# A change to a kernel

A Trainium2 kernel in raw Bass. Each change is traced through the code before it is run; then its result is given, and at the end why.

## The inputs

From the reference program:

~~~python
D_MODEL = 1024
BATCH = 1
SEQ = 1024
DEPTH = 1
DEC_BATCH = 1
DEC_SEQ = 64
PAST_LEN = 2048
CHUNK = 64
HEAD_DIM = 64
N_HEADS_A = 8
N_IDX_HEADS = 8
IDX_DIM = 64
TOPK_MAX = 256
N_HEADS_B = 8
N_KV_B = 2
GROUP_B = N_HEADS_B // N_KV_B
WINDOW = 128
WINDOW_CHUNKS = WINDOW // CHUNK
NUM_BUCKETS = 32
MAX_DISTANCE = 1024
D_FF = 4 * D_MODEL
EPS = 1e-6
Q_BLOCK = 128
NEG_INF = -1e30
WIDTH_A = N_HEADS_A * HEAD_DIM
WIDTH_B = N_HEADS_B * HEAD_DIM
SPLITS = (WIDTH_A, HEAD_DIM, HEAD_DIM, N_IDX_HEADS * IDX_DIM, IDX_DIM, N_IDX_HEADS,
          WIDTH_B, N_KV_B * HEAD_DIM, N_KV_B * HEAD_DIM, D_MODEL, D_MODEL)
IN_COLS = sum(SPLITS)
kernel_name = 'hybrid_stream_dsa_swa_step'
_drawn_inputs = setup_inputs
def setup_inputs(seed: int = 0) -> dict:
    key = jax.random.key(seed)
    ks = jax.random.split(key, 24)
    f32 = jnp.float32
    def nrm(k, shape, s):
        return jax.random.normal(k, shape, f32) * s
    w_c = min(WINDOW, PAST_LEN)
    return {
        'x_prompt': nrm(ks[0], (BATCH, SEQ, D_MODEL), 1.0),
        'x_sample': nrm(ks[1], (DEC_BATCH, DEC_SEQ, D_MODEL), 1.0),
        'cache_k_a': nrm(ks[2], (DEPTH, DEC_BATCH, PAST_LEN, HEAD_DIM), 1.0),
        'cache_v_a': nrm(ks[3], (DEPTH, DEC_BATCH, PAST_LEN, HEAD_DIM), 1.0),
        'cache_kidx': nrm(ks[4], (DEPTH, DEC_BATCH, PAST_LEN, IDX_DIM), 1.0),
        'cache_k_win': nrm(ks[5], (DEPTH, DEC_BATCH, w_c, N_KV_B, HEAD_DIM), 1.0),
        'cache_v_win': nrm(ks[6], (DEPTH, DEC_BATCH, w_c, N_KV_B, HEAD_DIM), 1.0),
        'c_prompt': nrm(ks[7], (BATCH, D_MODEL), 1.0),
        'c_sample': nrm(ks[8], (DEC_BATCH, D_MODEL), 1.0),
        'w_ada': nrm(ks[9], (DEPTH, D_MODEL, 6 * D_MODEL), 0.5 * D_MODEL ** -0.5),
        'b_ada': nrm(ks[10], (DEPTH, 6 * D_MODEL), 0.02),
        'g_norm1': 1.0 + nrm(ks[11], (DEPTH, D_MODEL), 0.05),
        'w_in': nrm(ks[12], (DEPTH, D_MODEL, IN_COLS), D_MODEL ** -0.5),
        'w_oa': nrm(ks[13], (DEPTH, WIDTH_A, D_MODEL), WIDTH_A ** -0.5),
        'w_ob': nrm(ks[14], (DEPTH, WIDTH_B, D_MODEL), WIDTH_B ** -0.5),
        'w_out': nrm(ks[15], (DEPTH, D_MODEL, D_MODEL), D_MODEL ** -0.5),
        'sinks': nrm(ks[16], (DEPTH, N_HEADS_B), 1.0),
        'rel_table': nrm(ks[17], (NUM_BUCKETS, N_HEADS_A + N_HEADS_B), 0.5),
        'g_norm2': 1.0 + nrm(ks[18], (DEPTH, D_MODEL), 0.05),
        'w_up': nrm(ks[19], (DEPTH, D_MODEL, D_FF), D_MODEL ** -0.5),
        'w_down': nrm(ks[20], (DEPTH, D_FF, D_MODEL), D_FF ** -0.5),
        'g_final': 1.0 + nrm(ks[21], (D_MODEL,), 0.05),
    }
def setup_inputs(seed=0):
    import zlib
    import numpy as np
    out = dict(_drawn_inputs(seed))
    spreads = {}
    factors = {'cache_k_a': 3.769,
     'cache_v_a': 3.176,
     'cache_kidx': 3.468,
     'sinks': 22.651,
     'rel_table': 4.677}
    for name, (base, spread) in spreads.items():
        noise = np.random.default_rng([zlib.crc32(name.encode()), seed]).standard_normal(out[name].shape)
        drawn = base * np.exp(spread * noise) if base else spread * noise
        out[name] = jnp.asarray(drawn.astype(out[name].dtype))
    for name, factor in factors.items():
        out[name] = (out[name] * factor).astype(out[name].dtype)
    return out
~~~

## The kernel

This version passes the check below. Parts that the changes do not touch are left out, as marked.

~~~python
from contextlib import ExitStack, contextmanager
import concourse.bass as bass
from concourse import mybir
F32 = mybir.dt.float32
F32R = mybir.dt.float32r
I32 = mybir.dt.int32
ALU = mybir.AluOpType
ACT = mybir.ActivationFunctionType
AX = mybir.AxisListType.X
P = 128
DM = 1024
SEQ = 1024
# ... lines 13 to 30 left out
ACTW = KT * TOK
# ... lines 32 to 75 left out
def attention_units():
    units = []
    for br in "ab":
        for pair in range(4):
            heads = [2 * pair, 2 * pair + 1]
            if br == "a":
# ... lines 82 to 85 left out
            for lanes, i in plan:
                w = P * (i + 1) if br == "a" else (P if i == 0 else 2 * P)
                units.append(dict(br=br, pair=pair, heads=lanes, lanes=len(lanes), blk=i, w=w))
            units.append(dict(br=br, pair=pair, heads=heads, lanes=1, blk=None, w=SKEYS if br == "a" else 3 * CHUNK))
    piece = group = 0
    weighs = [0, 0]
    for n, u in enumerate(units + [None] * 4):
        if u:
            u["n"] = n
            u["pieces"] = []
            for c0 in range(0, u["w"], 1024):
                u["pieces"].append((piece, c0, min(1024, u["w"] - c0)))
                piece += 1
            tiles = [(lane, kb) for lane in range(u["lanes"]) for kb in range(-(-u["w"] // P))]
            u["groups"] = []
            for k0 in range(0, len(tiles), 4):
                u["groups"].append((group, weighs[group % 2], tiles[k0:k0 + 4]))
                weighs[group % 2] += 1
                group += 1
        for m, last in enumerate(units[k] if 0 <= k < len(units) else None for k in (n - 2, n - 3, n - 4)):
# ... lines 106 to 108 left out
    return units
def hybrid_step(nc, x_prompt, x_sample, cache_k_a, cache_v_a, cache_kidx, cache_k_win, cache_v_win,
# ... lines 111 to 114 left out
    with ExitStack() as ctx:
        ARENA, ARENA_AT = 53200, 16512
        ctx.enter_context(nc.sbuf_tensor("arena", [P, ARENA], F32))
        def at(name, shape, dt, off):
            size = 1
            for s in shape[1:]:
                size *= s
            assert off + size <= ARENA, name
            return nc.alloc_sbuf_tensor_at(name, shape, dt, offset=ARENA_AT + 4 * off)
        A, B, C = 0, 2 * ACTW, 4 * ACTW
# ... lines 125 to 130 left out
        def keep(name, shape, dt=F32):
            size = 1
            for s in shape[1:]:
                size *= s
            t = at(name, shape, dt, small[0])
            small[0] += -(-size // 8) * 8
            return t
        ident = keep("ident", [P, P])
        swap = keep("swap", [P, P])
        swap_r = keep("swap_r", [P, P], F32R)
        diag_r = keep("diag_r", [P, P], F32R)
        z_out_at = small[0]
        z_out = keep("z_out", [P, 2, TOK])
        modT = keep("modT", [P, 48, 2])
        gain1 = keep("gain1", [P, KT, 2])
        gain2 = keep("gain2", [P, KT, 2])
        vecT = keep("vecT", [P, 80])
        sig_c = keep("sig_c", [P, 16])
        siluT = keep("siluT", [P, 16])
        w_tok = keep("w_tok", [P, NT, 8])
        row_sq = keep("row_sq", [P, NT])
        row_rstd = keep("row_rstd", [P, NT])
        key_bits = keep("key_bits", [P, NSEL], I32)
        bit = keep("bit", [P, 1], I32)
        cand = keep("cand", [P, NSEL], I32)
        flip = keep("flip", [P, NSEL], I32)
        thresh = keep("thresh", [P, NSEL], I32)
        count = keep("count", [P, NSEL])
        accept = keep("accept", [P, NSEL], I32)
        need = keep("need", [P, NSEL])
        key_low = keep("key_low", [P, NSEL], I32)
# ... lines 162 to 173 stand in the diff
        nsink_pair = keep("nsink_pair", [P, 4])
        ada_w = [at(f"ada_w{s}", [P, KT, 512], F32, B + 4096 * s) for s in range(2)]
        xT_out = [at(f"xT_out{s}", [P, KT, P], F32, B + 10240 + 1024 * s) for s in range(2)]
        h_f = [at(f"h_f{s}", [P, KT, P], F32, B + (12288, 14480)[s]) for s in range(2)]
        x_sq = at("x_sq", [P, DM], F32, B + 13312)
        vec_rows = at("vec_rows", [80, P], F32, B + 14336)
        table_sb = at("table_sb", [NBUCKETS, 16], F32, B + 14464)
        onehot = at("onehot", [NBUCKETS, RELS], F32, B + 14480)
        bias_rows = at("bias_rows", [16, RELS], F32, A)
        mod_rows = at("mod_rows", [2, 6 * DM], F32, C)
        x_tok = [at(f"x_tok{s}", [P, DM], F32, x_at) for s, x_at in
                 enumerate((C + 6144, C + 7168, B + 8192, B + 9216, z_out_at, z_out_at + 1024))]
        h_hi = at("h_hi", [P, KT, TOK], F32R, A)
        h_lo = at("h_lo", [P, KT, TOK], F32R, A + ACTW)
# ... lines 188 to 204 left out
        count_dump = at("count_dump", [P, SEL_W], F32, B)
        sign_dump = [at(f"sign_dump{s}", [P, SKEYS], F32, B + 12480 - s * SKEYS) for s in range(2)]
        kA_hi = at("kA_hi", [P, TOK], F32R, A)
        kA_lo = at("kA_lo", [P, TOK], F32R, A + 1088)
        kv_tok = at("kv_tok", [P, NT, P], F32, A + 2176)
        vb_tok = at("vb_tok", [P, NT, P], F32, A + 3328)
        cacheV = at("cacheV", [P, 16, HD], F32, A + 4480)
        biasA = [at(f"biasA{s}", [P, SEQ], F32, A + 5504 + 1024 * s) for s in range(2)]
        q_raw = at("q_raw", [P, TOK], F32, A + 7552)
        q_hl = [at(f"q_hl{s}", [P, TOK], F32R, (A + 8640, A + 9728, W + 3264, W + 4352, A + 4480, A + 5568)[s])
# ... lines 215 to 220 stand in the diff
        y_tok = [at(f"y_tok{s}", [P, NT, P], F32, (A + 16192, W + 2112, A + 1152)[s]) for s in range(3)]
        y_hi = [at(f"y{b}_hi", [P, 4, TOK], F32R, B + ACTW * n) for n, b in enumerate("AB")]
        y_lo = [at(f"y{b}_lo", [P, 4, TOK], F32R, B + ACTW * n + 4352) for n, b in enumerate("AB")]
        kAS_hi = at("kAS_hi", [P, PAST], F32R, B + ACTW)
        kAS_lo = at("kAS_lo", [P, PAST], F32R, B + ACTW + 2048)
        biasS = at("biasS", [P, SKEYS], F32, B + ACTW + 4096)
        tok_raw = [at(f"tok_raw{m}", [P, TOK], F32, (B + 7424, A + 8640, A + 9728, A + 10816)[m]) for m in range(4)]
        kA_raw = at("kA_raw", [P, TOK], F32, B + 6336)
        cacheA = at("cacheA", [P, 16, 2, HD], F32, B + 14912)
        kidx_tok = at("kidx_tok", [P, NT, P], F32, B + 3136)
# ... lines 231 to 236 left out
        biasBS = at("biasBS", [P, 4, 3 * CHUNK], F32, A)
        vwin = at("vwin", [P, P], F32, A + 768)
        kwin_d = at("kwin_d", [P, 2, 2, HD], F32, A + 896)
        kB_raw = at("kB_raw", [P, 2, TOK], F32, A + 4480)
        m_hi = at("m_hi", [P, KT, TOK], F32R, A)
        m_lo = at("m_lo", [P, KT, TOK], F32R, A + ACTW)
# ... lines 243 to 251 left out
        rstd_b = at("rstd_b", [P, TOK], F32, A + 3264)
        h2_n = at("h2_n", [P, 2, TOK], F32, A + 4352)
        h2_f = at("h2_f", [P, 2, TOK], F32, A + 6528)
        ones = at("ones", [P, P], F32, A + 8704)
        u_hi = at("u_hi", [P, 4, TOK], F32R, A)
        u_lo = at("u_lo", [P, 4, TOK], F32R, A + 4352)
        u_relu = at("u_relu", [P, 2, 368], F32, A + 8832)
        u_sq = at("u_sq", [P, 2, 368], F32, A + 9568)
        g_fin = at("g_fin", [P, DM], F32, A + 11016)
        y_sq = [at(f"y_sq{s}", [P, DM], F32, A + (12040, 15144)[s]) for s in range(2)]
        y_out = [at(f"y_out{s}", [P, DM], F32, A + 13064 + 1024 * s) for s in range(2)]
        fin_sq = at("fin_sq", [P, NT], F32, A + 15112)
        fin_rstd = at("fin_rstd", [P, NT], F32, A + 15128)
        psum = ctx.enter_context(nc.psum_tensor("psum", [P, 8, 512], F32))
        psum_w = psum[:, :, :].rearrange("p b c -> p (b c)")
        def bank(b, n=512, rows=slice(0, P)):
            return psum_w[rows, 512 * b:512 * b + n]
        zT = nc.dram_tensor("zT_scratch", (NTILE * P, TOK), F32, kind="Internal")
        xTd = nc.dram_tensor("xT_scratch", (DM, TOK), F32, kind="Internal")
        relF = nc.dram_tensor("rel_bias_scratch", (16, RELS), F32, kind="Internal")
        names = {}
        def sem(name):
            if name not in names:
                names[name] = ctx.enter_context(nc.semaphore(name))
            return names[name]
        block = ctx.enter_context(nc.Block())
        units = attention_units()
        NU = len(units)
        starts = [u["n"] + 1 for u in units if u["blk"] is None]
# ... lines 281 to 293 stand in the diff
            blk = min(n, P)
            return ap.rearrange("p (b c) -> p b c", c=blk)[:, :, ::-1]
        def blocks(ap, n):
            return ap.rearrange("p (b c) -> p b c", c=min(n, P))
        def pair_slot(pair):
            return 0 if pair % 2 == 0 else (1 if pair < 4 else 2)
        def q_slot(hh):
            return 2 * pair_slot(hh // 2) + hh % 2
        def through(n):
            return units[n - 1]["pieces"][-1][0] + 1
# ... lines 304 to 309 left out
        def sel_cols(n):
            if n < NSEL - 1:
                return slice(SEL_OFF[SEL_BLOCKS[n]], SEL_OFF[SEL_BLOCKS[n]] + P * (SEL_BLOCKS[n] + 1)), slice(0, P)
            return slice(SEL_SAMPLE, SEL_SAMPLE + SKEYS), slice(0, DEC)
        @block.sync
        def _(sp):
            jobs = Count()
            raw_in = sem("raw_in0"), sem("raw_in1")
            def twice(dst, make_src, signal):
                for half in range(2):
                    sp.dma_start(dst(slice(64 * half, 64 * half + 64)), make_src(half)).then_inc(signal, 16)
# ... lines 321 to 384 left out
            twice(lambda r: kI_raw[r, :], lambda half: bass.AP(zT, T_KI * P * TOK, [[TOK, HD], [1, TOK]]), sem("kI_in"))
            for half in range(2):
                sp.dma_start(cacheI[:, :, half, :], cache_kidx[0, 0].rearrange("(t p) d -> p t d", p=P))\
# ... lines 388 to 394 left out
            for n, b in enumerate(SEL_BLOCKS + [NBLK]):
# ... lines 396 to 398 left out
                twice(lambda r: qI_raw[r, :, 0:w],
                      lambda half: bass.AP(zT, T_QI * P * TOK + b * P, [[TOK, HD], [HD * TOK, 8], [1, w]]), sem("qI_in"))
# ... lines 401 to 406 left out
            twice(lambda r: kA_raw[r, :], lambda half: bass.AP(zT, T_KV * P * TOK, [[TOK, HD], [1, TOK]]), sem("kA_in"))
            for half in range(2):
                sp.dma_start(cacheA[:, :, half, :], cache_k_a[0, 0].rearrange("(t p) d -> p t d", p=P))\
# ... lines 410 to 418 left out
            def load_q(hh):
# ... lines 420 to 422 left out
                twice(lambda r: q_raw[r, :], lambda half: bass.AP(zT, row * TOK, [[TOK, HD], [1, TOK]]), sem("q_in"))
            def load_bias(pair):
                for half in range(2):
                    hh = 2 * pair + half
                    if pair:
                        sp.wait_ge(sem("biased"), starts[pair - 1] + (8, 12)[half])
                    sp.dma_start(biasA[half][:, :], bass.AP(relF, hh * RELS + REL0 - (SEQ - P) - (P - 1), [[1, P], [1, SEQ]]))\
                        .then_inc(sem(f"biasA_in{half}"), 16)
                if pair:
                    sp.wait_ge(sem("biased"), starts[pair])
                twice(lambda r: biasS[r, :],
                      lambda half: bass.AP(relF, (2 * pair + half) * RELS + REL0 - PAST - (DEC - 1), [[1, DEC], [1, SKEYS]]),
# ... lines 435 to 456 left out
            sp.wait_ge(sem("y_done"), NA)
            for half in range(2):
                r = slice(64 * half, 64 * half + 64)
                sp.dma_start(kwin_d[:, :, half, :], cache_k_win[0, 0]).then_inc(sem("kwin_in"), 16)
                sp.dma_start(kB_raw[r, :, :], bass.AP(zT, T_KB * P * TOK, [[TOK, HD], [HD * TOK, 2], [1, TOK]]))\
                    .then_inc(sem("kB_in"), 16)
                sp.dma_start(biasBS[r, :, :], bass.AP(relF, (8 + half) * RELS + REL0 - P - (DEC - 1),
# ... lines 464 to 476 left out
            for g, _ in units[NA - 1]["turn"]:
# ... lines 478 to 514 left out
        def _(pl):
# ... lines 516 to 554 left out
            for hh in range(16):
# ... lines 556 to 560 left out
                if hh % 2 == 1:
                    pair = hh // 2
                    if pair >= 2:
                        pl.wait_ge(sem("piece_made"), through(starts[pair - 1]))
                    for half in range(2):
                        pl.tensor_copy(q_pair[pair_slot(pair)][:, 64 * half:64 * half + 64],
                                       q_hl[q_slot(hh - 1 + half)][:, 0:DEC].bitcast(F32)).then_inc(sem("q_pair_done"), 1)
# ... lines 568 to 572 left out
        def _(pe):
# ... lines 574 to 590 left out
            def project(trips, after=None):
                with loop(pe, trips, dict(per)) as i:
                    for u in range(2):
                        start_job()
                        for g, (c0, n) in enumerate(GROUPS):
                            group_product(u, KT, range(KT), slice(0, P), h_hi, h_lo, range(KT), c0, n, 3 * u + g, first=(g == 0))
# ... lines 597 to 602 left out
            for m in range(5):
                ins = pe.matmul(bank(m, n_rel, slice(0, 16)), table_sb[:, :], onehot[:, n_rel * m:n_rel * (m + 1)],
# ... lines 605 to 610 left out
            def ada(n, in_count, slot):
                pe.wait_ge(sem(f"ada_in{slot}"), in_count)
                pe.wait_ge(sem("ada_out"), n)
                for k in range(KT):
                    ins = pe.matmul(bank(6 + slot, 512, slice(0, 2)), siluT[:, k::KT], ada_w[slot][:, k, :],
# ... lines 616 to 715 left out
            for m in range(4):
# ... lines 717 to 720 left out
                for t in range(NT):
                    n = P if t < NBLK else DEC
                    ins = pe.transpose(bank(b0, 1152, slice(0, n))[:, t * P:t * P + P], tok_raw[m][:, t * P:t * P + n], ident[:, :])
                ins.then_inc(sem("tok_turned"), 1)
            for name, v in (("tok_done", 4), ("kA_lo_done", 1), ("kAS_lo_done", 2), ("mask_ready", 1), ("cacheV_in", 16)):
                pe.wait_ge(sem(name), v)
            def logits(u):
                pair = u["pair"] + 4 * (u["br"] == "b")
                if u["blk"] is None:
                    pe.wait_ge(sem("q_pair_done"), 2 * (pair + 1))
                    queries = [q_pair[pair_slot(pair)][:, :]]
                else:
                    q0 = TOK - P - P * u["blk"]
                    hh = [8 * (u["br"] == "b") + h for h in u["heads"]]
                    pe.wait_ge(sem("q_split"), hh[-1] + 1)
# ... lines 736 to 744 stand in the diff
                                 for cc in range(0, w, 512)]
                    elif u["br"] == "a":
                        for cc in range(0, w, 512):
                            n, k0 = min(512, w - cc), c0 + cc
                            parts.append((cc, n, kAS_hi[:, k0:k0 + n], kAS_lo[:, k0:k0 + n]) if k0 < PAST
                                         else (cc, n, kA_hi[:, SEQ:TOK], kA_lo[:, SEQ:TOK]))
                    elif u["blk"] is not None:
                        k0 = max(0, u["blk"] - 1) * P
                        parts = [(0, w, kB_hi[:, g, k0:k0 + w], kB_lo[:, g, k0:k0 + w])]
                    else:
                        parts = [(0, P, kBS_hi[:, g, :], kBS_lo[:, g, :]),
# ... lines 756 to 762 stand in the diff
                            pe.matmul(out, q, khi, start=True, stop=False)
                            ins = pe.matmul(out, q, klo, start=False, stop=not (masked or diag))
                            if masked:
                                m0 = (SEL_SAMPLE if u["blk"] is None else SEL_OFF[u["blk"]]) + c0 + cc
                                ins = pe.matmul(out, swap_r[:, :], selmask[:, m0:m0 + n], start=False, stop=True)
                            if diag:
                                ins = pe.matmul(psum_w[:, out0 + w - P:out0 + w], swap_r[:, :], diag_r[:, :],
                                                start=False, stop=True)
                    ins.then_inc(sem("piece_made"), 1)
            def values(u, kb):
                own = u["w"] - P * kb < P
                if u["br"] == "a":
                    tok = kv_tok[:, kb if u["blk"] is not None else NBLK, HD:P]
                    return tok[0:DEC] if own else (tok if u["blk"] is not None else cacheV[:, kb, :])
                g = u["pair"] // 2
                c = slice(g * HD, g * HD + HD)
                if u["blk"] is not None:
                    return vb_tok[:, max(0, u["blk"] - 1) + kb, c]
                return vb_tok[0:DEC, NBLK, c] if own else vwin[:, c]
            def turn_probs(u, g, tiles):
                s, k = g % 2, g // 2
# ... lines 784 to 790 stand in the diff
                s, k = g % 2, g // 2
                pe.wait_ge(sem(f"turn_read{s}"), k + 1)
                last = -(-u["w"] // P) - 1
                for m, (lane, kb) in enumerate(tiles):
                    n = min(P, u["w"] - P * kb)
                    ins = pe.matmul(bank(6 + u["n"] % 2)[:, HD * lane:HD * lane + HD], probT[s][0:n, m * P:m * P + P],
                                    values(u, kb), start=(kb == 0), stop=(kb == last))
                ins.then_inc(sem(f"probT_used{s}"), 1)
            def turn_outputs(pair, part):
                pe.wait_ge(sem("y_done"), starts[pair + 1])
                for g, tl in units[starts[pair + 1] - 1]["turn"][part:part + 1]:
# ... lines 802 to 807 left out
            def weigh_all(u):
                groups = u["groups"]
                if u["n"] >= 2:
                    pe.wait_ge(sem("y_done"), u["n"] - 1)
                for k, (g, before, tiles) in enumerate(groups):
                    weigh(u, g, before, tiles)
                    if k + 2 < len(groups):
                        turn_probs(u, groups[k + 2][0], groups[k + 2][2])
            logits(units[0])
            logits(units[1])
            for u in units:
                n = u["n"]
# ... lines 820 to 829 stand in the diff
                    turn_outputs(pair, part)
                if n + 1 == NA:
                    pe.wait_ge(sem("kwin_in"), 32)
                    pe.wait_ge(sem("piece_biased"), through(NA))
                    for g in range(2):
                        ins = pe.transpose(bank(0)[:, g * P:g * P + P], kwin_d[:, g, :, :].rearrange("p a d -> p (a d)"), ident[:, :])
                    ins.then_inc(sem("kwin_turned"), 1)
                    pe.wait_ge(sem("kB_lo_done"), 2)
# ... lines 838 to 843 stand in the diff
            for g, _ in units[NU - 1]["turn"]:
                pe.wait_ge(sem(f"turn_read{g % 2}"), g // 2 + 1)
            per_mix = {jobs: 2, uses: 12}
            with loop(pe, 4, per_mix):
                for u in range(2):
                    start_job()
                    for g, (c0, n) in enumerate(GROUPS):
                        for br in range(2):
                            group_product(u, KT, range(4 * br, 4 * br + 4), slice(0, P), y_hi[br], y_lo[br], range(4),
                                          c0, n, 2 * g + br, first=(g == 0 and br == 0))
            with loop(pe, 4, dict(per)):
                for u in range(2):
                    start_job()
                    for g, (c0, n) in enumerate(GROUPS):
                        if u == 0:
                            pe.wait_ge(sem("mixed"), 6 + 22 + g)
                        group_product(u, KT, range(KT), slice(0, P), m_hi, m_lo, range(KT), c0, n, 3 * u + g, first=(g == 0))
# ... lines 861 to 868 left out
            with loop(pe, 8, {jobs: 8, uses: 36, u_made: 12}):
                for d in range(4):
                    start_job()
                    for g, (c0, n) in enumerate(GROUPS):
                        group_product(d % 2, KT, range(KT), slice(0, P), h2_hi, h2_lo, range(KT), c0, n, 3 * (d % 2) + g,
                                      first=(g == 0))
                for d in range(4):
                    start_job()
                    for q in range(2):
                        for g, (c0, n) in enumerate(GROUPS):
                            if d == 0 and q == 0:
                                pe.wait_ge(sem("u_done"), u_made.n + (10 + g))
                            group_product(d % 2, 4, range(4), slice(q * P, q * P + P), u_hi, u_lo, range(4),
                                          c0, n, 3 * q + g, first=(q == 0 and g == 0))
            pe.wait_ge(sem("bank_free"), uses.n + NBANK)
            for t in range(NT):
# ... lines 885 to 887 left out
                for k in range(KT):
                    ins = pe.transpose(bank(2 * (t % 4), 1024, slice(0, n))[:, k * P:k * P + P], xT[:, k, t * P:t * P + n], ident[:, :])
                ins.then_inc(sem("fin_turned"), 1)
        @block.scalar
        def _(ac):
# ... lines 893 to 895 left out
            for m in range(5):
                n = RELS // 5
                ins = ac.activation(bias_rows[:, n * m:n * m + n], bank(m, n, slice(0, 16)), ACT.Copy)
# ... lines 899 to 909 left out
            def ada_out(n, slot):
                ac.wait_ge(sem("ada_used"), n + 1)
                ac.activation(mod_rows[:, bass.ds(n * 512, 512)] if not isinstance(n, int) else mod_rows[:, n * 512:n * 512 + 512],
                              bank(6 + slot, 512, slice(0, 2)), ACT.Copy).then_inc(sem("ada_out"), 1)
# ... lines 914 to 998 left out
            keys_hi(kA_hi[:, :], kA_raw[:, :], "kA_in", 32, "kA_hi_done")
            for m in range(2):
                keys_hi(kAS_hi[:, 1024 * m:1024 * m + 1024], bank(6, 1024), "cacheA_turned", m + 1, "kAS_hi_done")
            ac.activation(selmask[DEC:P, SEL_SAMPLE:SEL_W], selmask[0:DEC, SEL_SAMPLE:SEL_W].bitcast(F32), ACT.Copy)\
                .then_inc(sem("mask_ready"), 1)
            ac.wait_ge(sem("tok_done"), 4)
            def q_hi(hh):
                ac.wait_ge(sem("q_in"), 32 * (hh + 1))
                if hh >= 4:
                    ac.wait_ge(sem("q_pair_done"), 2 * (hh // 2 - 1))
# ... lines 1009 to 1018 stand in the diff
                        sink = sink_b[:, u["heads"][lane]:u["heads"][lane] + 1] if u["blk"] is not None \
                            else sink_pair[:, u["pair"]:u["pair"] + 1]
                        ins = ac.activation(esink[:, s, lane:lane + 1], sink, ACT.Exp, bias=nmax[:, s, lane:lane + 1])
                ins.then_inc(sem("probs_made"), 1)
            def copy_turned(g, before, n):
                if g % 2 == 0:
                    return
                ac.wait_ge(sem("turned1"), g // 2 + 1)
                if before:
                    ac.wait_ge(sem("probT_used1"), before)
                ac.activation(probT[1][:, 0:n], bank(5, n), ACT.Copy).then_inc(sem("turn_read1"), 1)
            def turn_hi(pair, part):
                br, m = divmod(pair, 4)
                if pair == 0 and part == 0:
                    ac.wait_ge(sem("out_stored"), 16 * 12)
                for g, tl in units[starts[pair + 1] - 1]["turn"][part:part + 1]:
                    c0, n = tl[0] * P, min(4 * P, TOK - tl[0] * P)
                    ac.wait_ge(sem(f"turned{g % 2}"), g // 2 + 1)
                    ac.activation(blocks(y_hi[br][:, m, c0:c0 + n], n), forward(bank(4 + g % 2, n), n), ACT.Copy).then_inc(sem("turn_hi"), 1)
            q_hi(0)
            q_hi(1)
            ac.wait_ge(sem("sink_ready"), 1)
            probs(units[0])
            probs(units[1])
            for u in units:
                n = u["n"]
                for g, before, tiles in u["groups"][:2]:
                    copy_turned(g, before, P * len(tiles))
                if ahead(n):
                    probs(ahead(n))
                for g, before, tiles in u["groups"][2:]:
# ... lines 1050 to 1056 stand in the diff
                if n + 1 == NA:
                    ac.wait_ge(sem("kB_in"), 32)
                    keys_hi(kB_hi[:, :, :], kB_raw[:, :, :], "piece_made", through(NA), "kB_hi_done")
# ... lines 1060 to 1065 stand in the diff
            with loop(ac, 4, {mixes: 6, gates: 32}) as i:
                for u in range(2):
                    ac.wait_ge(sem(f"gate_in{u}"), gates.n + 32)
                    ac.activation(gate[u][:, :, :], gate[u][:, :, :], ACT.Sigmoid).then_inc(sem("gates_ready"), 1)
                    for g, (c0, n) in enumerate(GROUPS):
                        ac.wait_ge(sem("mix_summed"), mixes.next())
                        ac.activation(m_hi[:, bass.ds(i * 2 + u, 1), c0:c0 + n], mixS[(3 * u + g) % 2][:, 0:n].unsqueeze(1), ACT.Copy)\
                            .then_inc(sem("m_hi_done"), 1)
            sums = Count(GROUPS_BEFORE_OUT + NBANK)
            squares = Count()
            with loop(ac, 4, {sums: 6, squares: 2}) as i:
# ... lines 1077 to 1083 left out
            for k in range(KT):
                ac.wait_ge(sem("h2_scaled"), k + 1)
                for c, s in ((slice(0, SEQ), 0), (slice(SEQ, TOK), 1)):
# ... lines 1087 to 1102 left out
            def fin_square(t):
                n = P if t < NBLK else DEC
                ac.wait_ge(sem("fin_turned"), t + 1)
                ac.activation(y_sq[t % 2][0:n, :], bank(2 * (t % 4), 1024, slice(0, n)), ACT.Square,
# ... lines 1107 to 1115 left out
        def _(dv):
# ... lines 1117 to 1183 left out
            for m in range(2):
                c = slice(1024 * m, 1024 * m + 1024)
# ... lines 1186 to 1250 left out
            act_sel = slice(DVE_SEL, NSEL)
# ... lines 1252 to 1268 left out
            keys_lo(kA_lo[:, :], kA_raw[:, :], kA_hi[:, :], "kA_hi_done", 1, "kA_lo_done")
            for m in range(2):
                c = slice(1024 * m, 1024 * m + 1024)
                keys_lo(kAS_lo[:, c], bank(6, 1024), kAS_hi[:, c], "kAS_hi_done", m + 1, "kAS_lo_done")
            for m, dst in enumerate((kv_tok, kidx_tok, kb_tok, vb_tok)):
                dv.wait_ge(sem("tok_turned"), m + 1)
                b0 = 3 * (m % 2)
                dv.tensor_copy(dst[:, 0:NBLK, :].rearrange("p t c -> p (t c)"), bank(b0, 1024))
                dv.tensor_copy(dst[0:DEC, NBLK, :], bank(b0 + 2, P, slice(0, DEC))).then_inc(sem("tok_done"), 1)
            dv.wait_ge(sem("biasB_in"), 16)
# ... lines 1279 to 1298 stand in the diff
                    for g, _, _ in units[m]["groups"][-2:]:
                        dv.wait_ge(sem(f"turned{g % 2}"), g // 2 + 1)
                if u["br"] == "a" and u["blk"] is not None:
                    c = slice(SEQ - P - P * u["blk"], SEQ)
                    for h in u["heads"]:
                        dv.wait_ge(sem(f"biasA_in{h % 2}"), 16 * (u["pair"] + 1))
                    biases = [biasA[h % 2][:, c] for h in u["heads"]]
                elif u["br"] == "a":
                    dv.wait_ge(sem("biasS_in"), 32 * (u["pair"] + 1))
                    biases = [biasS[:, :]]
                elif u["blk"] is not None:
                    biases = [biasB[:, h, (P if u["blk"] == 0 else 0):2 * P] for h in u["heads"]]
                else:
                    dv.wait_ge(sem("biasBS_in"), 32)
                    biases = [biasBS[:, u["pair"], :]]
# ... lines 1314 to 1321 stand in the diff
                if between:
                    inverse(between)
                dv.wait_ge(sem("piece_biased"), u["pieces"][-1][0] + 1)
                lanes = slice(0, u["lanes"])
                top = mx[:, s, lanes]
                if len(u["pieces"]) > 1:
                    link(dv.tensor_reduce(mx[:, s, 3:4], mx[:, s, 0:3], AX, ALU.max))
                    top = mx[:, s, 3:4]
                if u["br"] == "a":
                    ins = dv.tensor_scalar(nmax[:, s, lanes], top, -1.0, None, ALU.mult)
                else:
                    h, pr = u["heads"][0], u["pair"]
                    nsink = nsink_b[:, h:h + 2] if u["blk"] is not None else nsink_pair[:, pr:pr + 1]
                    ins = dv.scalar_tensor_tensor(nmax[:, s, lanes], top, -1.0, nsink, ALU.mult, ALU.min)
                ins.then_inc(sem("biased"), 1)
            def copy_turned(g, before, n):
                if g % 2:
                    return
                dv.wait_ge(sem("turned0"), g // 2 + 1)
                if before:
                    dv.wait_ge(sem("probT_used0"), before)
                dv.tensor_copy(probT[0][:, 0:n], bank(4, n)).then_inc(sem("turn_read0"), 1)
            def turn_lo(pair, part):
                br, m = divmod(pair, 4)
                for g, tl in units[starts[pair + 1] - 1]["turn"][part:part + 1]:
                    c0, n = tl[0] * P, min(4 * P, TOK - tl[0] * P)
                    dv.wait_ge(sem("turn_hi"), 3 * pair + part + 1)
# ... lines 1349 to 1355 stand in the diff
                g, before, _ = u["groups"][-1]
                dv.wait_ge(sem(f"probT_used{g % 2}"), before + 1)
                if u["blk"] is None:
                    for half in range(2):
                        r = slice(64 * half, 64 * half + 64)
                        ins = dv.tensor_scalar(y[0:DEC, NBLK, HD * half:HD * half + HD], bank(6 + n % 2, HD, r),
                                               rden[r, s, 0:1], None, ALU.mult)
                elif u["lanes"] == 2:
                    ins = dv.tensor_tensor(y[:, u["blk"], :].rearrange("p (l d) -> p l d", l=2),
                                           bank(6 + n % 2, P).rearrange("p (l d) -> p l d", l=2),
                                           rden[:, s, :].unsqueeze(2).broadcast_to([P, 2, HD]), ALU.mult)
                else:
                    c = HD * (u["heads"][0] % 2)
                    ins = dv.tensor_scalar(y[:, u["blk"], c:c + HD], bank(6 + n % 2, HD), rden[:, s, 0:1], None, ALU.mult)
                ins.then_inc(sem("y_done"), 1)
            biased(units[0])
            biased(units[1])
            for u in units:
                n = u["n"]
                for g, before, tiles in u["groups"][:2]:
                    copy_turned(g, before, P * len(tiles))
                denominator(u)
                if ahead(n):
                    biased(ahead(n), between=u)
                else:
                    inverse(u)
                for g, before, tiles in u["groups"][2:]:
                    copy_turned(g, before, P * len(tiles))
                if n != NA:
                    normalised(u if n < NA else units[n - 1])
                for pair, part in turned_after(n):
                    turn_lo(pair, part)
                if n + 1 == NA:
                    keys_lo(kB_lo[:, :, :], kB_raw[:, :, :], kB_hi[:, :, :], "kB_hi_done", 1, "kB_lo_done")
                    keys_lo(kBS_lo[:, :, :].rearrange("p g k -> p (g k)"), bank(0, 2 * P),
# ... lines 1391 to 1396 stand in the diff
            dv.sem_inc(sem("mixed"), 6)
            uses.n = 3 * 32
            mixes, gates = Count(), Count()
            with loop(dv, 4, {uses: 12, mixes: 6, gates: 2}) as i:
                for u in range(2):
                    dv.wait_ge(sem("gates_ready"), gates.next())
                    for g, (c0, n) in enumerate(GROUPS):
                        s = (3 * u + g) % 2
                        dv.wait_ge(sem("acc_full"), uses.next() + 1)
                        dv.tensor_tensor(mixA[s][:, 0:n], bank(2 * g, n), gate[u][:, 0, c0:c0 + n], ALU.mult)\
# ... lines 1407 to 1484 left out
            for t in range(NT):
# ... lines 1486 to 1492 left out
                dv.scalar_tensor_tensor(y_out[t % 2][0:n, :], bank(2 * (t % 4), 1024, slice(0, n)), fin_rstd[0:n, t:t + 1],
# ... lines 1494 to 1514 left out
~~~

## The check

Each version is built for the chip and then run in the instruction-level simulator with its race detector on. The run must end, and the outputs must be finite and agree with the reference within bounds. A version can fail by a data race, a semaphore race, a deadlock, NaN or inf, wrong values, a read of memory that it has not written, or a refusal by the build. The simulator fills memory that was never written with NaN and refuses most reads of bytes that still belong to an earlier tile.

## Change 1, to the kernel above

~~~diff
--- before.py
+++ after.py
@@ -162,12 +162,12 @@
         key_carry = keep("key_carry", [P, NSEL], I32)
         above = keep("above", [P, NSEL], I32)
         normal = keep("normal", [P, NSEL])
-        mx = keep("mx", [P, 3, 4])
-        nmax = keep("nmax", [P, 3, 2])
-        rsum = keep("rsum", [P, 3, 2])
-        esink = keep("esink", [P, 3, 2])
-        den = keep("den", [P, 3, 2])
-        rden = keep("rden", [P, 3, 2])
+        mx = keep("mx", [P, 4, 4])
+        nmax = keep("nmax", [P, 4, 2])
+        rsum = keep("rsum", [P, 4, 2])
+        esink = keep("esink", [P, 4, 2])
+        den = keep("den", [P, 4, 2])
+        rden = keep("rden", [P, 4, 2])
         sink_b = keep("sink_b", [P, 8])
         sink_pair = keep("sink_pair", [P, 4])
         nsink_b = keep("nsink_b", [P, 8])
@@ -215,6 +215,7 @@
                 for s in range(6)]
         q_pair = [at(f"q_pair{s}", [P, P], F32R, (A + 10816, W + 5440, A + 6656)[s]) for s in range(3)]
         logit = [at(f"logit{s}", [P, 1024], F32, A + 10944 + 1024 * s) for s in range(3)]
+        logit_b = [at(f"logit_b{s}", [P, 512], F32, A + 10944 + 512 * s) for s in range(4)]
         logit_s = at("logit_s", [P, SKEYS], F32, W)
         logit_w = at("logit_w", [P, 3 * CHUNK], F32, A + 6784)
         probT = [at(f"probT{s}", [P, 4 * P], F32, A + 15168 + 512 * s) for s in range(2)]
@@ -281,13 +282,22 @@
         starts = [0] + starts
         NA = starts[4]
         def ahead(n):
-            return units[n + 2] if n + 2 < (NA if n < NA else NU) else None
+            k = n + (2 if n < NA else 3)
+            return units[k] if k < (NA if n < NA else NU) else None
         def turned_after(n):
             return [(p - 1, n - starts[p] - 1) for p in range(1, 8) if 1 <= n - starts[p] <= 3]
         def buffer(u):
             if u["blk"] is None:
                 return logit_s if u["br"] == "a" else logit_w
-            return logit[u["n"] % 3]
+            return logit[ring(u)] if u["br"] == "a" else logit_b[ring(u)]
+        def ring(u):
+            return u["n"] % 3 if u["br"] == "a" else (u["n"] - NA) % 4
+        def lane_at(u, lane):
+            return (512 if u["br"] == "a" else 256) * lane
+        def piece_at(u, piece):
+            return 1024 * (piece % 2) if u["br"] == "a" else 512 * ((piece - through(NA)) % 4)
+        def reuses(u, piece):
+            return piece - (1 if u["br"] == "a" else 3)
         mix_free = [max(g // 2 + 1 for g, _, _ in units[NU - 1]["groups"] + units[NU - 2]["groups"] + units[NU - 3]["groups"]
                         if g % 2 == s) for s in range(2)]
         def forward(ap, n):
@@ -736,9 +746,8 @@
                     queries = [q_hl[q_slot(h)][:, q0:q0 + P] for h in hh]
                 g = u["pair"] // 2
                 for piece, c0, w in u["pieces"]:
-                    if piece >= 2:
-                        pe.wait_ge(sem("piece_biased"), piece - 1)
-                    base = 2 * (piece % 2)
+                    if reuses(u, piece) > 0:
+                        pe.wait_ge(sem("piece_biased"), reuses(u, piece))
                     parts = []
                     if u["br"] == "a" and u["blk"] is not None:
                         parts = [(cc, min(512, w - cc), kA_hi[:, cc:cc + min(512, w - cc)], kA_lo[:, cc:cc + min(512, w - cc)])
@@ -756,7 +765,7 @@
                                  (P, DEC, kB_hi[:, g, SEQ:TOK], kB_lo[:, g, SEQ:TOK])]
                     for lane, q in enumerate(queries):
                         for cc, n, khi, klo in parts:
-                            out0 = 512 * (base + lane)
+                            out0 = piece_at(u, piece) + lane_at(u, lane)
                             out = psum_w[:, out0 + cc:out0 + cc + n]
                             masked = u["br"] == "a" and (u["blk"] is None or u["blk"] >= 2)
                             diag = u["br"] == "a" and not masked and cc + n == w
@@ -784,7 +793,7 @@
                 if k:
                     pe.wait_ge(sem(f"turn_read{s}"), k)
                 for m, (lane, kb) in enumerate(tiles):
-                    n, c = min(P, u["w"] - P * kb), 512 * lane + P * kb
+                    n, c = min(P, u["w"] - P * kb), lane_at(u, lane) + P * kb
                     ins = pe.transpose(bank(4 + s, 512, slice(0, n))[:, m * P:m * P + P], buffer(u)[:, c:c + n], ident[:, :])
                 ins.then_inc(sem(f"turned{s}"), 1)
             def weigh(u, g, before, tiles):
@@ -820,10 +829,10 @@
                 pe.wait_ge(sem("probs_made"), n + 1)
                 for g, _, tiles in u["groups"][:2]:
                     turn_probs(u, g, tiles)
+                if ahead(n):
+                    logits(ahead(n))
                 if n > NA:
                     weigh_all(units[n - 1])
-                if ahead(n):
-                    logits(ahead(n))
                 if n < NA:
                     weigh_all(u)
                 for pair, part in turned_after(n):
@@ -838,6 +847,7 @@
                     pe.wait_ge(sem("vwin_in"), 16)
                     logits(units[n + 1])
                     logits(units[n + 2])
+                    logits(units[n + 3])
             weigh_all(units[NU - 1])
             for part in range(3):
                 turn_outputs(7, part)
@@ -1009,10 +1019,10 @@
                     ac.wait_ge(sem("piece_made"), through(starts[hh // 2 - 1]))
                 ac.activation(q_hl[q_slot(hh)][:, :], q_raw[:, ::-1], ACT.Copy).then_inc(sem("q_hi"), 1)
             def probs(u):
-                s = u["n"] % 3
+                s = ring(u)
                 ac.wait_ge(sem("biased"), u["n"] + 1)
                 for lane in range(u["lanes"]):
-                    x = buffer(u)[:, 512 * lane:512 * lane + u["w"]]
+                    x = buffer(u)[:, lane_at(u, lane):lane_at(u, lane) + u["w"]]
                     ins = ac.activation(x, x, ACT.Exp, bias=nmax[:, s, lane:lane + 1], accum_out=rsum[:, s, lane:lane + 1])
                 if u["br"] == "b":
                     for lane in range(u["lanes"]):
@@ -1050,7 +1060,7 @@
                     copy_turned(g, before, P * len(tiles))
                 for pair in range(7):
                     for half in range(2):
-                        if n == starts[pair] + 3 + 3 * half:
+                        if n == starts[pair] + (3 if n < NA else 1) + 3 * half:
                             q_hi(2 * pair + 2 + half)
                 for pair, part in turned_after(n):
                     turn_hi(pair, part)
@@ -1060,6 +1070,7 @@
                     keys_hi(kBS_hi[:, :, :].rearrange("p g k -> p (g k)"), bank(0, 2 * P), "kwin_turned", 1, "kB_hi_done")
                     probs(units[n + 1])
                     probs(units[n + 2])
+                    probs(units[n + 3])
             for part in range(3):
                 turn_hi(7, part)
             mixes, gates = Count(), Count()
@@ -1279,20 +1290,20 @@
             link(dv.memset(biasB[64:P, :, 3 * CHUNK:4 * CHUNK], NEG))
             link(dv.memset(biasB[0:64, :, 0:CHUNK], NEG))
             def denominator(u):
-                s, L = u["n"] % 3, slice(0, u["lanes"])
+                s, L = ring(u), slice(0, u["lanes"])
                 dv.wait_ge(sem("probs_made"), u["n"] + 1)
                 if u["br"] == "b":
                     dv.tensor_tensor(den[:, s, L], rsum[:, s, L], esink[:, s, L], ALU.add).then_inc(sem("den_made"), 1)
             def inverse(u):
-                s, L = u["n"] % 3, slice(0, u["lanes"])
+                s, L = ring(u), slice(0, u["lanes"])
                 if u["br"] == "b":
                     dv.wait_ge(sem("den_made"), u["n"] - NA + 1)
                 total = den if u["br"] == "b" else rsum
                 dv.reciprocal(rden[:, s, L], total[:, s, L]).then_inc(sem("inverse_made"), 1)
             def biased(u, between=None):
-                s, n = u["n"] % 3, u["n"]
+                s, n = ring(u), u["n"]
                 if n >= 3:
-                    g = units[n - 3]["groups"][-1][0]
+                    g = units[n - 3 if u["br"] == "a" else max(n - 4, NA - 1)]["groups"][-1][0]
                     dv.wait_ge(sem(f"turned{g % 2}"), g // 2 + 1)
                 if u["blk"] is None and n >= starts[1]:
                     m = [p["n"] for p in units if p["blk"] is None and p["n"] < n][-1]
@@ -1314,8 +1325,8 @@
                 for m, (piece, c0, w) in enumerate(u["pieces"]):
                     dv.wait_ge(sem("piece_made"), piece + 1)
                     for lane, bias in enumerate(biases):
-                        o = 512 * lane + c0
-                        ins = dv.tensor_tensor_reduce(out=buffer(u)[:, o:o + w], in0=bank(2 * (piece % 2) + lane, w),
+                        o, at_ps = lane_at(u, lane) + c0, piece_at(u, piece) + lane_at(u, lane)
+                        ins = dv.tensor_tensor_reduce(out=buffer(u)[:, o:o + w], in0=psum_w[:, at_ps:at_ps + w],
                                                       in1=bias[:, c0:c0 + w], scale=1.0, scalar=-3e38, op0=ALU.add,
                                                       op1=ALU.max, accum_out=mx[:, s, m + lane:m + lane + 1])
                     ins.then_inc(sem("piece_biased"), 1)
@@ -1349,7 +1360,7 @@
                     dv.tensor_tensor(blocks(y_lo[br][:, m, c0:c0 + n], n), forward(bank(4 + g % 2, n), n),
                                      blocks(y_hi[br][:, m, c0:c0 + n].bitcast(F32), n), ALU.subtract).then_inc(sem(f"turn_read{g % 2}"), 1)
             def normalised(u):
-                n, s = u["n"], u["n"] % 3
+                n, s = u["n"], ring(u)
                 pair = u["pair"] + 4 * (u["br"] == "b")
                 y = y_tok[pair_slot(pair)]
                 dv.wait_ge(sem("inverse_made"), n + 1)
@@ -1391,6 +1402,7 @@
                             kBS_hi[:, :, :].rearrange("p g k -> p (g k)"), "kB_hi_done", 2, "kB_lo_done")
                     biased(units[n + 1])
                     biased(units[n + 2])
+                    biased(units[n + 3])
             normalised(units[NU - 1])
             for part in range(3):
                 turn_lo(7, part)
~~~

### Trace

1. Hunks in order.
- `mx`, `nmax`, `rsum`, `esink`, `den`, `rden` grow from 3 to 4 slots.
- `logit_b` is new: four 512-wide tiles at A+10944, over `logit[0]` and `logit[1]`.
- `ahead` looks 3 units on in branch b. New helpers are `ring`, `lane_at`, `piece_at`, `reuses`.
- `logits` and `turn_probs` index through them. PE issues `logits(ahead(n))` before `weigh_all(units[n-1])`.
- PE, ACT and DVE each prime a third b unit at n+1 == NA.
- ACT's `q_hi` comes two trips earlier in b.
- DVE's slot, turned wait and PSUM column change likewise.

2. Space. `keep` rounds up to 8: `mx` goes from 12 (16) to 16 (16), the pairs from 6 (8) to 8 (8). Nothing after them moves. `logit_b` ends at A+12992, within the old logit area, which ends at A+14016.

3. Unit numbers. `starts[pair-1] + (8, 12)[half]` fits 12 block units and a sample unit per a pair, so starts = 0, 13, 26, 39, 52; NA = 52. Branch b has 9 per pair: 61, 70, 79, NU = 88. An a sample has 3 pieces, so a pair has 15, and `through(NA)` = 60. Unit n of b has piece 60 + n - 52.

4. PSUM in b. Piece 60 goes to bank 0, 61 to 1, 62 to 2, 63 to 3, 64 to 0. Lanes lie at columns 0 and 256, w at most 256, so both fit in one bank. Do the lanes destroy each other's accumulation? The Trainium skill's PSUM page says that a first matmul clears written bits over the whole bank. The loop is `for lane`, then parts, so lane 0 has had `klo` added before lane 1's `start=True`. The data stays, and nothing adds to lane 0 again. In the sample each part also finishes before the next starts.

5. Is a bank rewritten before it is read? Piece 64 waits for `piece_biased` >= 61, which is piece 60 read. Piece 87 - 52 + 60 = 95 waits for 92, which is piece 91, the same bank 3. The first ones wait for 57 to 60, but PE has already waited for `through(NA)` = 60 before the kwin transposes, and for `kB_lo_done` 2, after which ACT and DVE have left bank 0. In a, piece 2 waits for 1 and piece 1 for nothing, with bases 0 and 1024, as the removed lines did. Turns use banks 4 and 5 and weighing 6 and 7, so the four banks meet no other user.

6. Logit slots. Unit 56 writes `logit_b[0]`, last used by 52; `max(56 - 4, 51)` = 52, so it waits for unit 52's last turn. Units 52 to 55 wait for unit 51's last turn. The skill's TensorE page says that matmuls complete in program order, so 49 and 50, which lie in the aliased `logit` tiles, have been transposed too. Unit 55 lands in slot 3, where only the a tiles were. The sample uses `logit_w`, guarded by the previous sample's turns; for 69 that is unit 60.

7. Small slots. Unit 51 has a slot 51 % 3 = 0, units 49 and 50 slots 1 and 2; 52, 53, 54 take 0, 1, 2. Can `nmax[0]` be overwritten by `biased(52)` while ACT reads it for 51? Turned(51) follows `probs_made` 52, so ACT has finished. `rsum[0]` is rewritten by `probs(52)`, which waits for `biased` 53; `inverse(51)` precedes that on DVE. In steady state `probs(56)` waits for `biased` 57, issued in DVE trip 53, after `denominator(52)` and `inverse(52)` in trip 52. `rden` is written in trip n and read by `normalised(n)` in trip n+1; its slot returns in trip n+4. These close.

8. Order of counts. `biased` rises 52, 53, 54 in trip 51, then 55 in trip 52, up to 87 in trip 84; trips 85 to 87 call `inverse` alone. `inverse_made` also stays in unit order. PE, ACT and DVE all follow the same `ahead`.

9. Does moving logits before weighing lock anything? PE trip n: `probs_made` n+1 (ACT trip n-3), turn n, logits(n+3) needing unit n-1 biased (DVE trip n-4), then weigh n-1 needing `y_done` n-2, i.e. unit n-3, normalised in DVE trip n-2. DVE trip n needs turned(n), pieces of n+3, then `probT_used` of n-1, all given by PE trip n in that order. ACT trip n needs turned(n) and `biased` n+4. No cycle. At trip 52 there is no weigh; 53 weighs 52; 87 is weighed after the loop. For probT, a b unit has one group of at most 4 tiles, so `before` still counts correctly.

10. Earlier `q_hi`. For pair 4: hh 10 at n = 53, hh 11 at n = 56; pair 5 gives 12 and 13 at 62 and 65. First consumer: logits(61) on PE in trip 58, waiting for `q_split` 12. ACT reaches trip 56 needing PE trip 56 only, so PE 58 can be supplied; at the old 55 and 58 the second would have been at the same trip, which the move avoids. No trip of an a unit changes: 42 and 45 give hh 8 and 9.

11. Is the slot free that early? hh 10 and 11 go to `q_hl[4]`, `q_hl[5]`, over `kB_raw` and `biasA`. ACT's `probs(56)` in trip 53 waits for `biased` 57, after DVE's `keys_lo(kB_lo...)`, so those reads have ended. hh 12 reuses pair 4's slot behind `q_pair_done` 10 and `piece_made` `through(starts[5])`, which covers unit 60. The q loads' order on the sync queue is left out; `q_in` for hh 10 is now needed at 53 rather than 55. The printed sync wait before it is `y_done` 52, reached in trip 51. The wait on `units[NA - 1]["turn"]` ends only in trip 55, so that load must not stand behind it.

12. Next phase. PE waits for the last turn reads, which DVE issues after `biased(87)`, so banks 0 to 3 have been read. `mix_free` still counts the last turned groups.

13. Weighing: the riskiest access is `biased(55)` and `biased(56)` into `logit_b`; `max(n - 4, NA - 1)` orders both. A remaining doubt is the hidden sync order for the earlier q. The forecast is a pass.

Verdict before the run: it passes the check (chance of passing: 85 in 100).

### Result

The version passed the check.

## Why change 1 passed

A near version deadlocked:

~~~text
DeadlockException: Deadlock detected!
simulate(): machine quiescent with 18 timeline(s) still parked — deadlock:
  core 0 I-4150: parked on SemWait { wait: SyncWait { sync_type: semaphore, id: 143, ant_name: Some("q_split"), wait_mode: sem_ge_imm, wait_value: Some(12), wait_reg: None }, receive_overhead_ns: 12 }
  core 0 I-505: parked on SemWait { wait: SyncWait { sync_type: semaphore, id: 143, ant_name: Some("q_split"), wait_mode: sem_ge_imm, wait_value: Some(12), wait_reg: None }, receive_overhead_ns: 0 }
[cut]
~~~

From that version to this one:

~~~diff
--- before.py
+++ after.py
@@ -1061,5 +1061,5 @@
                 for pair in range(7):
                     for half in range(2):
-                        if n == starts[pair] + 3 + 3 * half:
+                        if n == starts[pair] + (3 if n < NA else 1) + 3 * half:
                             q_hi(2 * pair + 2 + half)
                 for pair, part in turned_after(n):
~~~

The riskiest place is the look-ahead of 3. PE now issues `logits(ahead(n))` for unit 61, the first of the second b pair, in trip 58. For heads 10 and 11 it runs `pe.wait_ge(sem("q_split"), hh[-1] + 1)`, which is 12. On ACT, `probs(ahead(n))` stands before the `q_hi` loop in the same trip.

With `starts[pair] + 3 + 3 * half` and `starts[4]` = 52, `q_hi(11)` falls in trip 58, behind `probs` of unit 61. That waits for `biased` 62, which needs unit 61's piece from PE, and PE waits for `q_split` 12. This closes a cycle. The near run shows I-4150 and I-505 parked on `q_split` with value 12. The message does not name the other side; ACT's `probs` is the likely one.

`(3 if n < NA else 1)` puts `q_hi(10)` and `q_hi(11)` in trips 53 and 56, where the newest units that ACT's `probs` has waited for are 56 and 59. The rule comes from the code's queue order: a value must be produced before its engine waits on that value's consumer. With a look-ahead of 2, unit 61 was first needed in trip 59, so trip 58 was early enough.

PSUM reuse holds by `reuses`, and for the first b pieces by PE's earlier waits for `through(NA)` and `kB_lo_done`; `logit_b` reuse holds by `max(n - 4, NA - 1)`.

On a chip. No chip run of this version is shown, and a pass in the simulator leaves that open.

The trace in hindsight. The forecast was right. Step 10 decided it: it placed `q_split` 12 in trip 58, the second head at 56 against the old 58, and said "which the move avoids". It did not spell out that `probs` precedes `q_hi` on ACT, the link that makes the same trip fatal. Step 6 is false in one detail: unit 50 has slot 50 % 3 = 2, so it lies in `logit[2]`, from A+12992, which `logit_b` does not cover; the aliased `logit[0]` and `logit[1]` were last used by units 48 and 49. The wait for unit 51's last turn covers those too, so the step's conclusion stands. Recounted: trips 53 and 56, pieces 60 to 95, banks 0 to 3, `biased(87)` in trip 84. Step 3 inferred 12 block units per a pair from a printed wait, and 9 units per b pair rests on left-out lines. Step 11's order of q loads on the sync queue also rests on left-out lines; the pass settles that doubt for the simulated run.

To carry over. When a software pipeline's look-ahead grows, recount for each engine the trip that produces every operand of the unit now fetched earlier, and check that this production stands before the engine's own wait on that unit.
